# A change to a kernel

A Trainium2 kernel in raw Bass. Each change is traced through the code before it is run; then its result is given, and at the end why.

## The inputs

From the reference program:

~~~python
D_MODEL = 1024
BATCH = 1
SEQ = 256
DEPTH = 2
N_META = 16
GRID_W = 64
Q_BLOCK = 128
HEAD_DIM = 64
A_HEADS = D_MODEL // 256
A_VDIM = 2 * HEAD_DIM
B_HEADS = D_MODEL // 128
B_KV_HEADS = 2
C_HEADS = D_MODEL // 64
C_KV_HEADS = 2
WINDOW = 128
D_FF = 4 * D_MODEL
REL_BUCKETS = 32
REL_MAX_DIST = 128
REL_HEADS = A_HEADS + C_HEADS
ROPE_THETA = 10000.0
ROPE_AXIS_DIM = HEAD_DIM // 2
EPS = 1e-6
NEG_INF = -1e30
N_EVEN = (DEPTH + 1) // 2
N_ODD = DEPTH // 2
A_Q = A_HEADS * 2 * HEAD_DIM
A_K = A_HEADS * 2 * HEAD_DIM
A_V = A_HEADS * A_VDIM
B_Q = B_HEADS * HEAD_DIM
B_K = B_KV_HEADS * HEAD_DIM
B_V = B_KV_HEADS * HEAD_DIM
EVEN_SPLITS = (A_Q, A_Q + A_K, A_Q + A_K + A_V, A_Q + A_K + A_V + B_Q, A_Q + A_K + A_V + B_Q + B_K)
EVEN_IN = A_Q + A_K + A_V + B_Q + B_K + B_V
EVEN_MIX = A_HEADS * A_VDIM + B_HEADS * HEAD_DIM
C_Q = C_HEADS * HEAD_DIM
C_K = C_KV_HEADS * HEAD_DIM
ODD_SPLITS = (C_Q, C_Q + C_K)
ODD_IN = C_Q + 2 * C_K
ODD_MIX = C_HEADS * HEAD_DIM
def setup_inputs(seed=0):
    out = dict(first_inputs(seed))
    for name, value in second_inputs(seed + 1).items():
        if name != "x":
            out[name + "_2"] = value
    return out
def setup_inputs(seed=0):
    import zlib
    import numpy as np
    out = dict(_drawn_inputs(seed))
    spreads = {}
    factors = {'qk_norm': 2.93,
     'sinks': 8.0,
     'kv_norm_2': 4.58,
     'attn_norm_2': 8.0,
     'router_group_b_2': 6.098,
     'router_expert_b_2': 8.0}
    for name, (base, spread) in spreads.items():
        noise = np.random.default_rng([zlib.crc32(name.encode()), seed]).standard_normal(out[name].shape)
        drawn = base * np.exp(spread * noise) if base else spread * noise
        out[name] = __import__('jax').numpy.asarray(drawn.astype(out[name].dtype))
    for name, factor in factors.items():
        out[name] = (out[name] * factor).astype(out[name].dtype)
    return out
~~~

## The kernel

This version passes the check below. Parts that the changes do not touch are left out, as marked.

~~~python
import math
from contextlib import ExitStack
import numpy as np
import concourse.bass as bass
from concourse import mybir
F32 = mybir.dt.float32
F32R = mybir.dt.float32r
I32 = mybir.dt.int32
BF16 = mybir.dt.bfloat16
ALU = mybir.AluOpType
ACT = mybir.ActivationFunctionType
AX = mybir.AxisListType
P = 128
D = 1024
KC = D // P
META, REAL = 16, 256
# ... lines 17 to 23 left out
A_HEADS, C_HEADS = 4, 16
BUCKETS = 32
NREL = 2 * T0 - 1
TW = 416
# ... lines 28 to 39 left out
FFB = 8
NEG = -1e30
CONST = {}
_at = 0
for _name, _w in [("ident", 128), ("ones", 128), ("blk64", 128), ("rotq", 128), ("dup0", 128), ("rot0", 128),
                  ("dup1", 128), ("rot1", 128), ("rotm", 128), ("before", 128), ("iota", 128), ("cosb", T0),
                  ("sinb", T0), ("maskt", TW), ("decay", RET_H * REAL), ("cosr", REAL), ("sinr", REAL), ("cosm", REAL),
# ... lines 47 to 57 left out
DENSE = ([("in0", j) for j in IN0] + [("out0", j) for j in range(2)]
         + [("mlp0", j) for j in range(2 * FFB)]
         + [("in1", j) for j in range(3)] + [("out1", j) for j in range(2)]
         + [("mlp1", j) for j in range(2 * FFB)]
         + [("ret_in", j) for j in range(12)] + [("ret_out", j) for j in range(4)]
         + [("kv", j) for j in range(4)] + [("wq", j) for j in range(2)] + [("wo", j) for j in range(2)])
def constants():
# ... lines 65 to 105 left out
    put("maskt", np.where(np.abs(away) <= 128, 0, NEG))
# ... lines 107 to 116 left out
    first, room = np.zeros(EXPERTS, f), np.zeros(EXPERTS, f)
    for at, (step, row, rows) in enumerate(list(FIXED_ROWS) + [RANK_ROWS[r] for r in BY_PLACE]):
        first[at], room[at] = P * step + row, rows
# ... lines 120 to 130 left out
def program(nc, A, out, dbg=None):
# ... lines 132 to 139 left out
        before = {}
# ... lines 141 to 347 left out
    MLP = [dict(nu=4, nd=8, dq=2, T=T0, c0=0), dict(nu=2, nd=4, dq=1, T=REAL, c0=META)]
# ... lines 349 to 354 left out
    def mlp_full_any(l, what, b, q, parts=0):
        if what == "up" and b == 0:
            return MLP[l]["full"] + q + 1
        return mlp_full(l, what, b, q, parts) - (4 if what == "down" and b == FFB - 1 else 0)
    def mlp_tiles():
        return [("up", 0)] + [x for b in range(FFB - 1) for x in (("up", b + 1), ("down", b))] + [("down", FFB - 1)]
    def plan_mlp(l):
# ... lines 362 to 367 left out
        count["act"] += FFB * m["nu"]
        count["dve"] += FFB * m["nd"]
# ... lines 370 to 520 left out
    SW = T0 + 1
# ... lines 522 to 550 left out
    arena = sb("arena", [P, ARENA])
    ahead_b = arena[:, AHEAD_AT:AHEAD_AT + TILE]
    small = sb("small", [P, 448])
    def const(name, *dims):
        a = cst[:, CONST[name][0]:CONST[name][1]]
        return a.rearrange("p (a b) -> p a b", a=dims[0]) if dims else a
# ... lines 557 to 561 left out
    def area(n, *dims, at=None):
        a = pos[0] if at is None else at
        if at is None:
# ... lines 565 to 602 left out
    bias_c = area(C_HEADS * TW, C_HEADS, TW)
# ... lines 604 to 608 left out
    bias_m = cst[:, CONST["decay"][0] + 6 * SW:CONST["decay"][0] + 6 * SW + C_HEADS * 2 * (META + 1)].rearrange(
# ... lines 610 to 623 left out
    ro = area(16 * REAL, 16, REAL, at=0)
# ... lines 625 to 648 left out
    raw2 = area(8 * REAL, 8, REAL, at=0)
# ... lines 650 to 690 left out
    def run(a, at, n):
        return a[:, at:at + 512 * n].rearrange("p (k n) -> p k n", k=n)
# ... lines 693 to 705 left out
    sinks = tiny(16)
# ... lines 707 to 719 left out
    def query_column(q):
        return T0 - 1 + q
    def keys_of(tile_, at):
        return tile_[..., at - T0 + 1:at + 1][..., ::-1]
# ... lines 724 to 729 left out
    x_loaded, const_loaded, small_loaded = sem("x_loaded"), sem("const_loaded"), sem("small_loaded")
    oneh_loaded, tables_loaded, gains_loaded = sem("oneh_loaded"), sem("tables_loaded"), sem("gains_loaded")
    relrow_ready, relrow_saved, bias_a_loaded, bias_c_loaded = (sem("relrow_ready"), sem("relrow_saved"),
                                                               sem("bias_a_loaded"), sem("bias_c_loaded"))
# ... lines 734 to 739 left out
    bias_masked, meta_saved, least = sem("bias_masked"), sem("meta_saved"), sem("least")
# ... lines 741 to 760 left out
    def from_mlp(l):
        m = MLP[l]
        per = KC // m["nd"]
        return lambda c: (dve_drained, m["dve"] + m["nd"] * (FFB - 1) + c // per + 1)
# ... lines 765 to 788 left out
    def quarter_view(key, q):
# ... lines 790 to 794 left out
        down = name.startswith("mlp") and (j == 2 * FFB - 1 or (j > 0 and j % 2 == 0))
# ... lines 796 to 809 left out
    def _(sp):
# ... lines 811 to 816 left out
                    sp.wait_ge(*tile_free(t["after"]))
            sp.dma_start(ring[:, t["slot"], :], A["w_dense"][t["n"], :, :]).then_inc(w_full[t["slot"]], 16)
        late = CONST["decay"][0]
        def load_mlp(l):
# ... lines 821 to 827 left out
            with sp.Fori(1, FFB // 2) as i:
# ... lines 829 to 833 left out
        def load_experts(l):
# ... lines 835 to 892 left out
            load_ranked(4, four[3], 0)
            load_ranked(2, four[0], 1)
            load_ranked(5, four[1], 1)
            read_by(3, 0)
            load_ranked(6, four[2], 1)
            read_by(3, 1)
            load_ranked(7, four[3], 1)
            read_by(3, 2)
            load_ranked(0, four[0], 2)
            read_by(4, 0)
            for x, s in ((1, 3), (2, 1), (3, 4)):
                load_ranked(s, four[x], 2)
            a, b = ranked(1), ranked(11)
            load_ranked_pieces(a, 0)
            read_by(4, 1)
            load_ranked(6, b, 0)
            load_ranked(7, a, 1)
            load_ranked(2, b, 1)
            load_ranked(5, a, 2)
            c, d = ranked(2), ranked(10)
            read_by(4, 2)
            load_ranked(3, b, 2)
            load_ranked(1, c, 0)
            load_ranked(4, d, 0)
            load_ranked(0, c, 1)
            read_by(5, 0)
            load_ranked(6, d, 1)
            read_by(5, 1)
            load_ranked(2, c, 2)
            read_by(5, 2)
            load_ranked(5, d, 2)
            with sp.Fori(STEPS - 1, pairs) as p:
                e = [sp.value_load(expert_i[0:1, bass.ds(p * 2 + (x + RANKED - 2 * STEPS), 1)], min_val=0,
                                   max_val=EXPERTS - 1) for x in range(2)]
                for w in range(3):
                    sp.wait_ge(moe[l]["pe"], p * 6 + pe_read[w])
                    for x in range(2):
                        s = 3 + 4 * x if w == 0 else 3 * x + w
                        sp.dma_start(expert_slot(s),
                                     A["w_expert"][l, bass.ds(e[x] * 3 + w, 1), :, :].rearrange("a p n -> p (a n)")
                                     ).then_inc(moe_w[l][s], 16)
            return pairs
        pe_read = {0: 6 - 6, 1: 7 - 6, 2: 11 - 6}
        pairs = None
        sp.dma_start(hT[:, :, :], A["x"][:, :, :]).then_inc(x_loaded, 16)
        sp.dma_start(gain[:, :], A["gains"][:, :]).then_inc(gains_loaded, 16)
        sp.dma_start(cst[:, 0:2 * P], A["constants"][:, 0:2 * P]).then_inc(const_loaded, 16)
        for key in LOADS:
            if key == ("in0", IN0[1]):
                sp.dma_start(onehot_table, A["rel_table"][:, :]).then_inc(oneh_loaded, 16)
                sp.dma_start(onehot[:, 0:NREL], A["onehot"][:, :]).then_inc(oneh_loaded, 16)
            if key == ("in0", IN0[2]):
                sp.dma_start(cst[:, 2 * P:late], A["constants"][:, 2 * P:late]).then_inc(tables_loaded, 16)
            if key[0].startswith("mlp"):
                if key[1] == 0:
                    load_mlp(int(key[0][-1]))
                continue
            load(key, pairs)
            if key == ("ret_out", 3):
                pairs = load_experts(0)
        load_experts(1)
        for c in range(KC):
            sp.wait_ge(out_ready, c + 1)
            sp.dma_start(out[c * P:(c + 1) * P, :], xn[:, c, META:T0]).then_inc(out_saved, 16)
        sp.wait_ge(out_saved, 16 * KC)
    @block.gpsimd
    def _(pool):
        pool.wait_ge(x_loaded, 16)
        for c in range(KC):
            pool.tensor_tensor(xn[:, c, :], hT[:, c, :], hT[:, c, :], ALU.mult).then_inc(x_squared, 1)
        pool.wait_ge(relrow_ready, 1)
        pool.dma_start(A["scratch"][:, :], relrow[:, 0:NREL]).then_inc(relrow_saved, 16)
# ... lines 965 to 970 stand in the diff
            per = 4 // m["nu"]
            before = FFB * MLP[0]["nu"] if l else 0
            r2 = rms[:, 1, cols].unsqueeze(1).to_broadcast([P, per, m["T"]])
            pool.wait_ge(r_ready, INVERSE[2 * l + 1])
            def square(b, n, first=False):
                pool.wait_ge(act_drained, b * m["nu"] + (m["act"] + n + 1))
                if not first:
                    pool.wait_ge(hl_ready, b * m["nu"] + (before - m["nu"] + n + 1))
                pieces = slice(per * n, per * (n + 1))
                pool.tensor_tensor(hid[:, pieces, cols], relu[:, pieces, cols], relu[:, pieces, cols],
                                   ALU.mult).then_inc(pool_squared, 1)
                pool.wait_ge(pool_squared, b * m["nu"] + (before + n + 1))
# ... lines 983 to 991 stand in the diff
                part = squares2 if x else xn[:, :, c0:c0 + T]
                pool.wait_ge(sq_ready, sq_base[i] + 8 * x + 1)
                for c in range(1, KC):
                    pool.wait_ge(sq_ready, sq_base[i] + 8 * x + c + 1)
                    if c >= 2:
                        pool.wait_ge(folded, FOLDS[i] + 7 * x + c - 1)
                    pool.tensor_tensor(part[:, 0, :], part[:, 0, :], part[:, c, :], ALU.add).then_inc(folded, 1)
        fold(1)
        pool.wait_ge(dve_drained, uses["ob", 7]["drained"])
# ... lines 1001 to 1007 stand in the diff
            pool.tensor_copy(bias_m[:, :, t, 1:META + 1], keys_of(bias_c, at)[:, :, 0:META])
# ... lines 1009 to 1019 stand in the diff
        fold(5)
        for l, last in enumerate((("ret_out", 7), ("wo", 3))):
            pool.wait_ge(psum_full, uses[last]["full"])
            for a in (yeh[:, :], yel[:, :], oht[:, :]):
                ins = pool.memset(a.bitcast(F32), 0.0)
            ins.then_inc(moe[l]["zeroed"], 1)
            if l == 0:
                fold(7)
    @block.tensor
    def _(pe):
        def take(key):
            for e, n in uses[key]["before"].items():
                pe.wait_ge(drained[e], n)
            return psum[:, uses[key]["banks"][0], :] if len(uses[key].get("banks", [0])) == 1 else None
        def got(key):
            pe.wait_ge(drained[uses[key]["by"]], uses[key]["drained"])
        def weights(key):
            t = tile[key]
            pe.wait_ge(w_full[t["slot"]], 16 * t["load"])
            return slot(t["slot"])
        def three(o, c, k, cols, high, low, start, stop):
            pe.matmul(o, wl[:, c % 4, cols], high, start=start, stop=False)
            pe.matmul(o, wh[:, c % 4, cols], low, start=False, stop=False)
            return pe.matmul(o, wh[:, c % 4, cols], high, start=False, stop=stop)
        def keep_busy(o, n):
            for _ in range(n):
                pe.matmul(o[:, 0:REAL], const("ones"), cst[:, 0:REAL], start=True, stop=True)
        def columns(key, high, low, T, split=None, idle=0):
            o = take(key)
            keep_busy(o, idle)
            c0 = uses[key]["quarter"]
            per = 2 if T == REAL else 1
            for c in range(per):
                pe.wait_ge(wl_ready, c0 + c + 1)
                for k in range(KC):
                    if split is not None and c == 0:
                        pe.wait_ge(xl_ready, split_base[split] + (k + 1))
                    mm = three(o[:, c * T:(c + 1) * T], c0 + c, k, slice(k * P, (k + 1) * P), high[:, k, :],
                               low[:, k, :], k == 0, k == KC - 1)
                mm.then_inc(psum_full, 1)
        def opening(split, blocks, one_bank, high, low):
            b = split_base[split]
            (o0, c0), (o1, c1) = blocks
            def product(o, c, part, k, x, start=False, stop=False):
                return pe.matmul(o, part[:, c % 4, k * P:(k + 1) * P], x[:, k, :], start=start, stop=stop,
                                 skip_group_check=True)
            pe.wait_ge(wl_ready, c0 + 1)
            pe.wait_ge(wh_ready, c1 + 1)
            for k in range(KC):
                pe.wait_ge(xh_ready, b + (k + 1))
                product(o0, c0, wl, k, high, start=(k == 0))
                product(o0, c0, wh, k, high)
                product(o1, c1, wh, k, high, start=(k == 0 and not one_bank))
            for k in range(KC):
                pe.wait_ge(xl_ready, b + (k + 1))
                mm = product(o0, c0, wh, k, low, stop=(k == KC - 1))
            mm.then_inc(psum_full, 1)
            for k in range(KC):
                product(o1, c1, wh, k, low)
            pe.wait_ge(wl_ready, c1 + 1)
            for k in range(KC):
                mm = product(o1, c1, wl, k, high, stop=(k == KC - 1))
            mm.then_inc(psum_full, 1)
        def open_pair(key, high, low, split, idle=0):
            o = take(key)
            keep_busy(o, idle)
            c0 = uses[key]["quarter"]
            opening(split, [(o[:, 0:REAL], c0), (o[:, REAL:2 * REAL], c0 + 1)], True, high, low)
        def rows(key, w, first, n, x, a, b):
            o = take(key)
            for k in range(KC):
                mm = pe.matmul(o[0:b - a, 0:n], x[:, k, a:b], w[:, k, first:first + n],
# ... lines 1092 to 1235 left out
        def mlp(l):
            m = MLP[l]
            T, nu, nd, dq, c0 = m["T"], m["nu"], m["nd"], m["dq"], m["c0"]
            per = KC // nd
            base = m["quarter"]
            hbase = FFB * MLP[0]["nu"] if l else 0
# ... lines 1242 to 1246 left out
            def up(b, c, parity, first=False, second=False):
                if first:
                    where = [psum[:, 0, 0:T], psum[:, 1, 0:T] if nu == 4 else psum[:, 0, T:2 * T]]
                    opening(split, [(o, c + q) for q, o in enumerate(where)], nu == 2, xh[:, :, c0:T0], xl[:, :, c0:T0])
                for q in range(2 if first else 0, 4):
                    pe.wait_ge(wl_ready, b * 8 + (c + q + 1))
                    n = q // per
                    if not first and not (second and nu == 2) and q % per == 0:
                        pe.wait_ge(act_drained, b * nu + (m["act"] + n + 1 - 4))
                    o = psum[:, n if nu == 4 else 2 * parity + n, T * (q % per):T * (q % per) + T]
# ... lines 1257 to 1260 left out
            def down(b, c, parity, first=False):
                for n in range(nd):
# ... lines 1263 to 1267 left out
                    for x in range(per):
                        o = psum[:, 4 + n % 4, x * T:(x + 1) * T]
                        for k in range(4):
                            if n == 0 and x == 0 and (k * nu) % 4 == 0:
                                pe.wait_ge(hl_ready, b * nu + (hbase + k * nu // 4 + 1))
                            a = 256 * k + P * ((n * per + x) % 2)
                            mm = three(o, c + q, k, slice(a, a + P), hh[:, parity, k, 0:T],
                                       hl[:, parity, k, 0:T], k == 0, k == 3)
# ... lines 1276 to 1285 left out
            with pe.Fori(1, 3) as i:
# ... lines 1287 to 1289 left out
            up(FFB - 1, base - 4, 1)
            down(FFB - 2, base + 8, 0)
            down(FFB - 1, base + 4, 1)
# ... lines 1293 to 1450 left out
        for n in range(8):
            if n == 6:
                pe.wait_ge(small_loaded, 48)
# ... lines 1454 to 1470 left out
        def experts(l):
# ... lines 1472 to 1489 left out
            def scatter(done):
                for c in range(KC):
                    for high, part in enumerate((yel, yeh)):
                        mm = pe.matmul(psum[:, 4 + c // 2, REAL * (c % 2):REAL * (c % 2) + REAL],
                                       part[:, c * P:(c + 1) * P], oht[:, :], start=False, stop=done and high == 1,
# ... lines 1495 to 1535 left out
            def step(p, ranges, gates, ups, downs, first=False):
                pe.wait_ge(M["xe_act"], p + 1)
                pe.wait_ge(M["xe_dve"], p + 1)
                for g, tiles in enumerate((gates, ups)):
                    for s, loads in tiles:
                        pe.wait_ge(moe_w[l][s], loads * (64 if s == PIECED else 16))
                    w = [s for s, _ in tiles]
                    for k in range(KC):
                        mm = spread_over(ranges, w, 8, g, xe, k, slice(0, 512), k == 0, k == KC - 1)
                    mm.then_inc(M["pe"], 1)
                    if first and g == 0:
                        late_routing()
                pe.wait_ge(M["y_low"], p + 1)
                pe.wait_ge(M["oht"], p + 1)
                scatter(False).then_inc(M["pe"], 1)
                pe.wait_ge(M["hidden"], p + 1)
                if first:
                    got(("rows", l))
                    got(("slotw", l))
                for f in range(4):
                    mm = pe.transpose(psum[:, 2, f * P:(f + 1) * P], hs[:, f * P:(f + 1) * P], const("ident"))
                mm.then_inc(M["pe"], 1)
                pe.wait_ge(M["onehot"], p + 2)
                gather()
                pe.wait_ge(M["turned"], p + 1)
                for s, loads in downs:
                    pe.wait_ge(moe_w[l][s], loads * 16)
                w = [s for s, _ in downs]
                for f in range(4):
                    for half in range(2):
                        mm = spread_over(ranges, w, 4, 2 + half, hmid, f, slice(512 * half, 512 * half + 512), f == 0, f == 3)
                mm.then_inc(M["pe"], 1)
            step(0, HALVES, ((0, 1), (3, 1)), ((1, 1), (4, 1)), ((2, 1), (5, 1)), first=True)
            step(1, SMALL, ((6, 1), (7, 1), (0, 2)), ((8, 1), (3, 2), (1, 2)), ((4, 2), (2, 2), (5, 2)))
            step(2, ALONE, ((6, 2),), ((7, 2),), ((0, 3),))
            step(3, FOUR, ((8, 2), (3, 3), (1, 3), (4, 3)), ((2, 3), (5, 3), (6, 3), (7, 3)),
                 ((0, 4), (3, 4), (1, 4), (4, 4)))
            step(4, WIDE, ((8, 3), (6, 4)), ((7, 4), (2, 4)), ((5, 4), (3, 5)))
            step(5, WIDE, ((1, 5), (4, 5)), ((0, 5), (6, 5)), ((2, 5), (5, 5)))
            pe.wait_ge(route_ready, l + 1)
            pairs = pe.value_load(pairs_i[0:1, 0:1], min_val=STEPS, max_val=PAIRS)
            with pe.Fori(STEPS - 1, pairs) as p:
                step(p, HALVES, ((3, p), (7, p - 1)), ((1, p), (4, p)), ((2, p), (5, p)))
# ... lines 1579 to 1664 left out
    def _(act):
        chain = [0]
        def link(ins):
            chain[0] += 1
            ins.then_inc(act_chain, 1)
# ... lines 1670 to 1677 left out
        act.dma_start(sinks, A["sinks"][:, :]).then_inc(small_loaded, 16)
        act.dma_start(lamv, A["lam"][:, :].rearrange("p (a b) -> p a b", a=4)).then_inc(small_loaded, 16)
        act.dma_start(router[:, :, :], A["router"][:, :, :]).then_inc(small_loaded, 16)
# ... lines 1681 to 1725 left out
        def root(i):
            _, T, _, _ = NORMS[i]
# ... lines 1728 to 1767 left out
        def exponentials(s):
# ... lines 1769 to 1777 left out
            for m in range(2):
                ins = act.activation(S0[0:n, s % 3, m, :], src[0:n, m, 0:T0], ACT.Exp, bias=nm[0:n, s % 2, m:m + 1],
                                     scale=0.125 if j >= 4 else -1.0, accum_out=rsum[0:n, s % 2, m:m + 1])
            ins.then_inc(exp_done, 1)
# ... lines 1782 to 1786 left out
            a, b = QT[t]
            o = full(("turn0", s))
            o = o if j >= 4 else o.unsqueeze(1)
            M = 1 if j < 4 else 2
            for m in range(M):
                act.activation(pT[:, j % 2, 0:2, m, a:b],
                               o[:, m, 0:2 * P].rearrange("p (k q) -> p k q", k=2)[:, :, 0:b - a], ACT.Copy)
            act.activation(pT[0:META, j % 2, 2, 0:M, a:b], o[0:META, 0:M, 2 * P:2 * P + b - a],
                           ACT.Copy).then_inc(act_drained, 1)
        def square_output(h):
            if h == 0:
                act.wait_ge(qk_normed, 5)
            act.wait_ge(act_drained, uses["pv0", h]["drained"])
            act.activation(sub_sq[:, (h + 2) % 4, :], xn[:, h, :], ACT.Square).then_inc(subsq_ready, 1)
        for s in range(N0 + 5):
            if s in BLOCK0:
                stay_ahead(BLOCK0[s])
            if s in HALF0:
                stay_ahead(("oa", HALF0[s]))
            if s < N0:
                exponentials(s)
            if s == 0:
                act.wait_ge(lam_prod, 1)
                act.activation(lam2, lam2, ACT.Exp).then_inc(lam_exp, 1)
            if s in TURN_V0:
                values_turned(TURN_V0[s])
            if s == SPLIT0:
                act.wait_ge(psum_full, uses["va", 3]["full"])
                split_input("att0", 4, xn[:, 4:8, :], xh[:, 4:8, :],
                            lambda c: (act_drained, uses["pv0", 4 + c]["drained"]))
            if pv0(s - 1) is not None and pv0(s - 1) < 4:
                square_output(pv0(s - 1))
            for h in SUBLN0.get(s, ()):
                drain(("subln", h), sub_rms[:, h, :], lambda o: o[:, 0:T0], ACT.Sqrt, bias=eps[:, 0:1], scale=1.0 / P)
            for h in HIGH0.get(s, ()):
                act.wait_ge(sub_done, h + 1)
                act.activation(xh[:, h, :], xn[:, h, :], ACT.Copy).then_inc(xh_ready, 1)
            if 2 <= s < N0 + 2:
                turned0(s - 2)
            if pv0(s) is not None:
                drain(("pv0", pv0(s)), xn[:, pv0(s), :], lambda o: o[:, 0:T0])
        act.wait_ge(sub_done, 4)
        act.activation(xh[:, 3, :], xn[:, 3, :], ACT.Copy).then_inc(xh_ready, 1)
        for n in range(8):
            stay_ahead(("ob", n))
        def mlp(l):
            m = MLP[l]
            T, nu = m["T"], m["nu"]
            pieces = 4 // nu
            name = f"mlp{l}"
            hbase = FFB * MLP[0]["nu"] if l else 0
            def split(x, i):
                key = (name, x // 4)
                act.wait_ge(w_full[tile[key]["slot"]], i * 16 + 16 * tile[key]["load"])
                act.wait_ge(psum_full, mlp_read(l, x - 4, i))
                act.activation(split_view(wh, key, m["quarter"] + x), quarter_view(key, x % 4),
                               ACT.Copy).then_inc(wh_ready, 1)
            def relu_piece(b, q, parity, first=False):
                if q % pieces != pieces - 1:
                    return
                n = q // pieces
                act.wait_ge(psum_full, m["full"] + q + 1 if first else mlp_full(l, "up", b, q))
                if not first:
                    act.wait_ge(hid_ready, b * nu + (hbase + n + 1 - nu))
                bk = n if nu == 4 else 2 * parity + n
                act.activation(relu[:, pieces * n:pieces * (n + 1), 0:T],
                               psum[:, bk, 0:pieces * T].rearrange("p (c t) -> p c t", c=pieces),
                               ACT.Relu).then_inc(act_drained, 1)
            def high(b, n, parity, first=False):
                if n >= nu:
                    return
                act.wait_ge(hid_ready, b * nu + (hbase + n + 1))
                if not first:
# ... lines 1860 to 1880 stand in the diff
                    step(i * 2 + x, x, lambda q: split(4 + 8 * x + q + AHEAD, i))
            done[0] = m["quarter"] + 4 + 8 * (FFB - 2) + AHEAD
            step(FFB - 2, 0, static(FFB - 2))
            for q in range(4):
                split_weights(m["quarter"] + 60 + q + 1 + AHEAD)
        spread(1, (psum_full, uses["ob", 7]["full"]), uses["ob", 7]["quarter"] + 1)
        mlp(0)
        spread(2, (psum_full, read[uses["kc", 0]["quarter"] - 1]), uses["kc", 0]["quarter"])
        root(2)
        stay_ahead(("vc", 0))
        stay_ahead(("qc", 0))
        o = full(("vturn1", 0))
        act.activation(vc[:, 0:2, :], o[:, 0:2 * P].rearrange("p (k d) -> p k d", k=2), ACT.Copy)
        act.activation(vc[0:META, 2, :], o[0:META, 2 * P:3 * P], ACT.Copy).then_inc(act_drained, 1)
        stay_ahead(("qc", 1))
        for s in range(N1 + 3):
            if s in BLOCK1:
                stay_ahead(("qc", BLOCK1[s]))
            if s in HALF1:
                stay_ahead(("out1a", HALF1[s]))
            if s == N1:
                stay_ahead(("out1", 0))
            if s < N1:
                act.wait_ge(dve_drained, uses["score1", s]["drained"])
                for m in range(2):
                    ins = act.activation(S1[:, s % 3, m, :], S1[:, s % 3, m, :], ACT.Exp, bias=nm[:, s % 2, m:m + 1],
                                         scale=-1.0, accum_out=rsum[:, s % 2, m:m + 1])
                ins.then_inc(exp_done, 1)
            for c in SPLIT1.get(s, ()):
                act.wait_ge(act_drained, uses["pv1", c]["drained"])
                act.wait_ge(psum_full, uses["qc", 7]["full"])
                act.activation(xh[:, c, META:T0], xn[:, c, META:T0], ACT.Copy).then_inc(xh_ready, 1)
            if 2 <= s < N1 + 2:
                j, t = UNITS1[s - 2]
                o = full(("turn1", s - 2))
                act.activation(pT1[:, j % 2, :, 0:2, t * P:t * P + P],
                               o[:, :, 0:2 * P].rearrange("p m (k q) -> p m k q", k=2), ACT.Copy)
                act.activation(pT1[0:META, j % 2, :, 2, t * P:t * P + P], o[0:META, :, 2 * P:3 * P],
                               ACT.Copy).then_inc(act_drained, 1)
            if pv1(s) is not None:
                drain(("pv1", pv1(s)), xn[:, pv1(s), META:T0], lambda o: o[:, 0:REAL])
        act.wait_ge(act_drained, uses["pv1", 7]["drained"])
        act.activation(xh[:, 7, META:T0], xn[:, 7, META:T0], ACT.Copy).then_inc(xh_ready, 1)
        for n in range(4):
            stay_ahead(("out1", n))
        spread(3, (psum_full, uses["out1", 3]["full"]), uses["out1", 3]["quarter"] + 1)
        mlp(1)
        spread(5, (psum_full, read[uses["ret_qk", 0]["quarter"] - 1]), uses["ret_qk", 0]["quarter"])
        for n in range(8):
            stay_ahead(("ret_qk", n))
            if n == 2:
                act.wait_ge(sum_full, SUMS[5])
                o = psum[:, uses["norm", 5]["banks"][0], :]
                act.wait_ge(both_summed, 1)
                act.activation(rms[:, 0, 0:REAL], rms[:, 0, 0:REAL], ACT.Sqrt).then_inc(both_summed, 1)
                act.activation(rms4, o[:, 0:REAL], ACT.Sqrt, bias=eps[:, 0:1], scale=1.0 / D).then_inc(sum_drained, 1)
        for j in range(4):
            stay_ahead(("ret_v", j))
            drain(("ret_v", j), rv[:, :, 512 * j:512 * j + 512], lambda o: o)
        def silu(n):
            act.wait_ge(gate_scaled, n + 1)
            act.activation(rg[:, 2 * n:2 * n + 2, :], rg[:, 2 * n:2 * n + 2, :], ACT.Silu).then_inc(gate_done, 1)
        def gated(g):
            act.wait_ge(ret_y, g + 1)
            for c in range(4 * g, 4 * g + 4):
                act.activation(yh[:, c, :], ro[:, c, :], ACT.Copy).then_inc(xh_ready, 1)
        for n in range(8):
            stay_ahead(("ret_g", n))
            if 1 <= n <= RET_H:
                if n >= 2:
                    act.wait_ge(ret_scaled, n - 1)
                drain(("ret_sq", n - 1), rms[:, 0, 0:REAL], lambda o: o[:, 0:REAL], ACT.Sqrt, bias=eps[:, 0:1],
                      scale=1.0 / 512)
# ... lines 1954 to 1980 left out
        def experts(l):
# ... lines 1982 to 2003 left out
            with act.Fori(0, pairs) as p:
# ... lines 2005 to 2041 left out
        for s in range(HEADS2 + 3):
            if s in FILL2 and FILL2[s][0] != "mv":
                stay_ahead(FILL2[s])
            if s < HEADS2:
                act.wait_ge(dve_drained, uses["mscore", s]["drained"])
                for t, (a, b) in enumerate(((0, P), (P, 384))):
                    ins = act.activation(mS[:, s % 3, a:b], mS[:, s % 3, a:b], ACT.Exp, bias=nm[:, s % 2, t:t + 1],
                                         scale=-1.0, accum_out=rsum[:, s % 2, t:t + 1])
                ins.then_inc(mexp, 1)
# ... lines 2051 to 2068 left out
    def _(v):
        chain = [0]
        def link(ins):
            chain[0] += 1
            ins.then_inc(dve_chain, 1)
# ... lines 2074 to 2091 left out
        def low(name, c, src, high, dst):
            v.wait_ge(xh_ready, split_base[name] + c + 1)
            v.tensor_tensor(dst[:, c, :], src[:, c, :], high[:, c, :].bitcast(F32), ALU.subtract).then_inc(xl_ready, 1)
# ... lines 2095 to 2108 left out
        def mean_square(i):
            T = NORMS[i][1]
# ... lines 2111 to 2182 left out
        v.wait_ge(small_loaded, 48)
# ... lines 2184 to 2187 left out
        def maxima(s):
# ... lines 2189 to 2197 left out
            b = keys_of(bias_a[0:n, j, :], query_column(QT[t][0]))
            for m in range(2):
                ins = v.tensor_tensor_reduce(out=S0[0:n, s % 3, m, :], in0=o[0:n, m, 0:T0], in1=b, scale=-0.125,
                                             scalar=-NEG, op0=ALU.add, op1=ALU.min, accum_out=nm[0:n, par, m:m + 1])
            ins.then_inc(dve_drained, 1)
# ... lines 2203 to 2227 left out
                            o[:, 0:per * T].rearrange("p (c t) -> p c t", c=per), ALU.add).then_inc(dve_drained, 1)
        for s in range(N0 + 5):
            if s < N0:
                maxima(s)
            if 1 <= s <= N0:
                weigh0(s - 1)
            if s == 2:
                v.wait_ge(lam_exp, 1)
                link(v.tensor_tensor(neg_lam, lam2[:, 1:2], lam2[:, 0:1], ALU.subtract))
                link(v.tensor_scalar(neg_lam, neg_lam, -(0.8 - 0.6 * math.exp(0.0)), None, ALU.add))
                v.wait_ge(bias_a_loaded, 16)
            if s + 1 in ROT0:
                normalize(ROT0[s + 1])
            if s in ROT0:
                rope_queries(ROT0[s])
            if s in BLOCK0:
                stay_ahead(BLOCK0[s])
                evict(BLOCK0[s])
            if s == SPLIT0:
                for k in range(4, 8):
                    low_output(k)
            for k in HIGH0.get(s, ()):
                low_output(k)
            for h in SUBLN0.get(s, ()):
                subnorm(h)
            if s in HALF0:
                stay_ahead(("oa", HALF0[s]))
                residual(("oa", HALF0[s]), HALF0[s], 1, T0, 0)
        low_output(3)
        for n in range(8):
            if n == 0:
                stay_ahead(("ob", 0))
            v.wait_ge(dve_drained, uses["oa", n]["drained"])
            residual(("ob", n), n, 1, T0, 0)
            stay_ahead(("ob", n))
        def mlp(l):
            m = MLP[l]
            T, nu, nd, dq, c0 = m["T"], m["nu"], m["nd"], m["dq"], m["c0"]
            pieces = KC // nd
            name = f"mlp{l}"
            hbase = FFB * MLP[0]["nu"] if l else 0
            def split(x, i):
                key = (name, x // 4)
                c = m["quarter"] + x
                v.wait_ge(wh_ready, i * 16 + (c + 1))
                v.tensor_tensor(split_view(wl, key, c), quarter_view(key, x % 4), split_view(wh, key, c).bitcast(F32),
                                ALU.subtract).then_inc(wl_ready, 1)
            def low_hidden(b, n, parity):
                if n >= nu:
                    return
                v.wait_ge(hh_ready, b * nu + (hbase + n + 1))
                piece = slice(n * 4 // nu, (n + 1) * 4 // nu)
                v.tensor_tensor(hl[:, parity, piece, 0:T], hid[:, piece, 0:T], hh[:, parity, piece, 0:T].bitcast(F32),
                                ALU.subtract).then_inc(hl_ready, 1)
            def sums(b, q, last=False):
                for x in range(dq):
                    n = dq * q + x
                    v.wait_ge(psum_full, mlp_full_any(l, "down", b, q, dq - 1 - x) if last
                              else mlp_full(l, "down", b, q, dq - 1 - x))
                    v.wait_ge(dve_drained, b * nd + (m["dve"] + n - nd + 1))
                    h = hT[:, pieces * n:pieces * (n + 1), c0:T0]
                    v.tensor_tensor(h, h, psum[:, 4 + n % 4, 0:pieces * T].rearrange("p (c t) -> p c t", c=pieces),
                                    ALU.add).then_inc(dve_drained, 1)
            def step(b, parity, ahead):
                for q in range(4):
                    ahead(q)
                for q in range(4):
                    ahead(4 + q)
                    low_hidden(b + 1, q, 1 - parity)
                    sums(b, q)
            def static(b):
                return lambda q: split_weights(m["quarter"] + 4 + 8 * b + q + 1 + AHEAD)
# ... lines 2300 to 2305 stand in the diff
            with v.Fori(1, 3) as i:
                for x in range(2):
                    step(i * 2 + x, x, lambda q: split(4 + 8 * x + q + AHEAD, i))
            done[0] = m["quarter"] + 4 + 8 * (FFB - 2) + AHEAD
            step(FFB - 2, 0, static(FFB - 2))
            for q in range(4):
                split_weights(m["quarter"] + 60 + q + 1 + AHEAD)
                sums(FFB - 1, q, last=True)
        spread("norm1", 0, T0, 1)
        mlp(0)
        spread("norm2", 0, T0, 2)
        for x in range(2):
            ins = v.memset(kc[:, x, 0:1], 0.0)
        ins.then_inc(zero_col, 1)
        stay_ahead(("kc", 0))
        v.wait_ge(sum_drained, SUMS[2])
        v.reciprocal(rms[:, 1, :], rms[:, 0, :]).then_inc(r_ready, 1)
        v.wait_ge(r_ready, INVERSE[2])
        v.tensor_tensor(kcraw, full(("kc", 0))[:, 0:T0], rms[:, 1, :], ALU.mult).then_inc(dve_drained, 1)
        stay_ahead(("vc", 0))
        v.tensor_tensor(vcraw, full(("vc", 0))[:, 0:T0], rms[:, 1, :], ALU.mult).then_inc(dve_drained, 1)
        for x in range(2):
            v.tensor_copy(kc[:, x, 1:SW], full(("kdup1", x))[:, 0:T0]).then_inc(dve_drained, 1)
        def evict1(j):
            stay_ahead(("qc", j))
            v.tensor_tensor(qc[:, j, :], full(("qc", j))[:, 0:REAL], rms[:, 1, META:T0], ALU.mult).then_inc(dve_drained, 1)
        def weigh1(s):
            par = s % 2
            v.wait_ge(exp_done, N0 + s + 1)
            link(v.reciprocal(rinv[:, par, :], rsum[:, par, :]))
            v.tensor_tensor(S1[:, s % 3, :, 1:SW], S1[:, s % 3, :, 1:SW],
                            rinv[:, par, :].unsqueeze(2).to_broadcast([P, 2, T0]), ALU.mult).then_inc(probs_ready, 1)
        evict1(0)
        evict1(1)
        for s in range(N1 + 3):
            if s < N1:
                o = full(("score1", s))
                if s >= 3:
                    v.wait_ge(psum_full, uses["turn1", s - 3]["full"])
                j, t = UNITS1[s]
                if t == 0:
                    v.wait_ge(bias_masked, 2 * (j // 2) + 2)
                at = query_column(META + P * t)
                for m in range(2):
                    ins = v.tensor_tensor_reduce(out=S1[:, s % 3, m, 0:META + 1], in0=o[:, m, 0:META + 1],
                                                 in1=bias_m[:, 2 * j + m, t, :], scale=-0.125, scalar=-NEG, op0=ALU.add,
                                                 op1=ALU.min, accum_out=nms[:, s % 2, m:m + 1])
                ins.then_inc(least, 1)
                v.wait_ge(least, s + 1)
                for m in range(2):
                    ins = v.tensor_tensor_reduce(out=S1[:, s % 3, m, META + 1:SW], in0=o[:, m, META + 1:SW],
                                                 in1=keys_of(bias_c[:, 2 * j + m, :], at)[:, META:T0], scale=-0.125,
                                                 scalar=nms[:, s % 2, m:m + 1], op0=ALU.add, op1=ALU.min,
                                                 accum_out=nm[:, s % 2, m:m + 1])
                ins.then_inc(dve_drained, 1)
            if 1 <= s <= N1:
                weigh1(s - 1)
            if s in BLOCK1:
                evict1(BLOCK1[s])
            for c in SPLIT1.get(s, ()):
                low("att1", c, xn[:, :, META:T0], xh[:, :, META:T0], xl[:, :, META:T0])
            if s in HALF1:
                n = HALF1[s]
                stay_ahead(("out1a", n))
                residual(("out1a", n), 2 * n, 2, REAL, META)
            if s == N1:
                stay_ahead(("out1", 0))
        low("att1", 7, xn[:, :, META:T0], xh[:, :, META:T0], xl[:, :, META:T0])
        for n in range(4):
            v.wait_ge(dve_drained, uses["out1a", n]["drained"])
            residual(("out1", n), 2 * n, 2, REAL, META)
            stay_ahead(("out1", n))
        spread("norm3", META, REAL, 3)
# ... lines 2379 to 2484 left out
        def experts(l):
            M = moe[l]
            v.tensor_copy(rank_w[:, 0, :], const("before"))
# ... lines 2488 to 2490 left out
            v.wait_ge(small_loaded, 48)
# ... lines 2492 to 2496 left out
            for tt in range(2):
                ins = v.scalar_tensor_tensor(out=lg[:, tt, :], in0=o[:, 20 * tt:20 * tt + 20], scalar=rtok[:, tt:tt + 1],
                                             in1=rbias[l], op0=ALU.mult, op1=ALU.add)
            ins.then_inc(dve_drained, 1)
# ... lines 2501 to 2512 left out
            for kk in range(2):
                ins = v.tensor_tensor(m16[:, kk, :, :].rearrange("p a (g e) -> p a g e", g=4), by_t[:, kk, :, 1:5, :],
                                      group.unsqueeze(3).to_broadcast([P, 2, 4, 4]), ALU.mult)
            link(ins)
# ... lines 2517 to 2528 left out
            def compare(at):
                return v.tensor_tensor(eq4, iota, flat(at).unsqueeze(2).to_broadcast([P, 4, P]), ALU.is_equal)
            def one_hots(at):
                by_k = eq4.rearrange("p (t k) s -> p t k s", t=2)
                v.tensor_tensor(oh, by_k[:, :, 0, :], by_k[:, :, 1, :], ALU.add).then_inc(M["onehot"], 1)
                return v.tensor_scalar(gpw, at, -float(P), None, ALU.add)
# ... lines 2535 to 2617 left out
            def loop_link(ins, p, n):
                ins.then_inc(M["chain"], 1)
                v.wait_ge(M["chain"], p * 4 + (n + 1))
            with v.Fori(0, pairs) as p:
# ... lines 2622 to 2675 left out
        for s in range(HEADS2 + 3):
            if s < HEADS2:
# ... lines 2678 to 2680 left out
                for t, (a, b) in enumerate(((0, P), (P, 384))):
                    ins = v.tensor_tensor_reduce(out=mS[:, s % 3, a:b], in0=o[:, a:b], in1=const("causal")[:, a:b],
                                                 scale=-float(P) ** -0.5, scalar=-NEG, op0=ALU.add, op1=ALU.min,
                                                 accum_out=nm[:, s % 2, t:t + 1])
                ins.then_inc(dve_drained, 1)
# ... lines 2686 to 2718 left out
def kernel(**inputs):
# ... lines 2720 to 2723 left out
    def mlp(l):
        up = _tiles(a["w_up"][l])
        down = [_flat(a["w_down"][l][512 * j:512 * j + 512])[None] for j in range(FFB)]
        dense.append(up[0:1])
        for j in range(FFB - 1):
# ... lines 2729 to 2748 left out
    arrays = {
# ... lines 2750 to 2756 left out
        "sinks": np.broadcast_to(a["sinks"][0][None], (P, C_HEADS)),
# ... lines 2758 to 2774 left out
~~~

## The check

Each version is built for the chip and then run in the instruction-level simulator with its race detector on. The run must end, and the outputs must be finite and agree with the reference within bounds. A version can fail by a data race, a semaphore race, a deadlock, NaN or inf, wrong values, a read of memory that it has not written, or a refusal by the build. The simulator fills memory that was never written with NaN and refuses most reads of bytes that still belong to an earlier tile.

## Change 1, to the kernel above

~~~diff
--- before.py
+++ after.py
@@ -965,6 +965,10 @@
         pool.wait_ge(relrow_saved, 16)
         src = bass.AP(A["scratch"].tensor, 0, [[1, P], [NREL, A_HEADS], [1, TW]])
         pool.dma_start(bias_a, src).then_inc(bias_a_loaded, 16)
+        def mask_edge(x):
+            edge = bias_c[:, 4 * (x // 2):4 * (x // 2) + 4, META + REAL * (x % 2):META + REAL * (x % 2) + P]
+            pool.tensor_tensor(edge, edge, const("maskt")[:, META + REAL * (x % 2):META + REAL * (x % 2) + P].unsqueeze(1)
+                               .to_broadcast([P, 4, P]), ALU.add).then_inc(bias_masked, 1)
         def squares(l):
             m = MLP[l]
             cols = slice(0, m["T"])
@@ -983,9 +987,17 @@
                 pool.tensor_tensor(hid[:, pieces, cols], hid[:, pieces, cols], r2, ALU.mult).then_inc(hid_ready, 1)
             for n in range(m["nu"]):
                 square(0, n, first=True)
-            with pool.Fori(1, FFB) as b:
-                for n in range(m["nu"]):
-                    square(b, n)
+            if l == 0:
+                pool.wait_ge(bias_c_loaded, 16)
+                for b in range(1, FFB):
+                    for n in range(m["nu"]):
+                        square(b, n)
+                    for x in ((0, 1) if b == 1 else (b,)):
+                        mask_edge(x)
+            else:
+                with pool.Fori(1, FFB) as b:
+                    for n in range(m["nu"]):
+                        square(b, n)
         def fold(i):
             c0, T, _, _ = NORMS[i]
             for x in range(2 if i == 5 else 1):
@@ -1001,7 +1013,6 @@
         src = bass.AP(A["scratch"].tensor, A_HEADS * NREL, [[1, P], [NREL, C_HEADS], [1, TW]])
         pool.dma_start(bias_c, src).then_inc(bias_c_loaded, 16)
         squares(0)
-        pool.wait_ge(bias_c_loaded, 16)
         pool.wait_ge(small_loaded, 48)
         for t in range(2):
             at = query_column(META + P * t)
@@ -1009,11 +1020,6 @@
             ins = pool.tensor_scalar(bias_m[:, :, t, 0:1], sinks.unsqueeze(2), 8.0, None, ALU.mult)
         ins.then_inc(meta_saved, 1)
         pool.wait_ge(meta_saved, 1)
-        for j in range(4):
-            for a in (META, META + REAL):
-                edge = bias_c[:, 4 * j:4 * j + 4, a:a + P]
-                pool.tensor_tensor(edge, edge, const("maskt")[:, a:a + P].unsqueeze(1).to_broadcast([P, 4, P]),
-                                   ALU.add).then_inc(bias_masked, 1)
         fold(2)
         fold(3)
         squares(1)
@@ -1860,21 +1866,26 @@
                     act.wait_ge(psum_full, mlp_full(l, "down", b - 2, 3))
                 piece = slice(pieces * n, pieces * (n + 1))
                 act.activation(hh[:, parity, piece, 0:T], hid[:, piece, 0:T], ACT.Copy).then_inc(hh_ready, 1)
-            def step(b, parity, ahead, first=False):
+            def step(b, parity, ahead):
                 for q in range(4):
                     ahead(q)
                     relu_piece(b + 1, q, 1 - parity)
                 for q in range(4):
                     ahead(4 + q)
-                    high(b + 1, q, 1 - parity, first)
+                    high(b + 1, q, 1 - parity)
             def static(b):
                 return lambda q: split_weights(m["quarter"] + 4 + 8 * b + q + 1 + AHEAD)
             for q in range(4):
                 split_weights(m["quarter"] + q + 1 + AHEAD)
                 relu_piece(0, q, 0, first=True)
-            for n in range(nu):
-                high(0, n, 0, first=True)
-            step(0, 0, static(0), first=True)
+            ahead = static(0)
+            for q in range(4):
+                ahead(min(q + 1, 3))
+                high(0, q, 0, first=True)
+                relu_piece(1, q, 1)
+            for q in range(4):
+                ahead(4 + q)
+                high(1, q, 1, True)
             step(1, 1, static(1))
             with act.Fori(1, 3) as i:
                 for x in range(2):
@@ -2300,6 +2311,7 @@
             split_weights(m["quarter"] + 4 + AHEAD)
             mean_square(2 * l + 1)
             for n in range(nu):
+                static(0)(min(n + 1, 3))
                 low_hidden(0, n, 0)
             step(0, 0, static(0))
             step(1, 1, static(1))
~~~

### Trace

1. Hunks in order.
 - Pool, new `mask_edge(x)`: in-place add on `bias_c` heads 4*(x//2)..+4, columns 16..143 (x even) or 272..399 (x odd), with `maskt`; increments `bias_masked`.
 - Pool `squares`: for l == 0, a wait on `bias_c_loaded`, the loop over b unrolled, and masks 0 and 1 after b=1, then mask b after each b.
 - Pool after `squares(0)`: the wait on `bias_c_loaded` goes.
 - Pool after `meta_saved`: the old mask loop goes.
 - ACT `mlp`: `high(0, q)` interleaved with `relu_piece(1, q)`, and weight splits brought forward; touches `hh`, `relu`, `wh`.
 - DVE `mlp`: `static(0)(min(n + 1, 3))` before each `low_hidden(0, n)`; touches `wl`, `hl`.

2. Does the mask set stay complete? The calls are x = 0, 1 at b=1, then 2, 3, ..., 7: eight increments. The old loop ran j = 0..3 with a = 16, 272, which is the same order. The largest DVE wait is `2 * (j // 2) + 2` with j=7, giving 8. The count closes.

3. Can the Pool wait on `bias_c_loaded` hang? The DMA is issued by the Pool itself just before `squares(0)`, after `pool.wait_ge(dve_drained, uses["ob", 7]["drained"])`. Nothing in that DMA needs mlp0, so the wait is met. `square(1, n)` then waits for `act_drained` 4 + act + n + 1 and `hl_ready` n + 1. The second is the low half of block 0, which needs the first squares but none of block 1's. No cycle starts here.

4. ACT order, l=0 (nu=4, pieces=1). Trip q=0: `ahead(1)`, `high(0,0)` on `hid_ready` 1, then `relu_piece(1,0)` on `hid_ready` 4+0+1-4 = 1 and on the `psum_full` of up(1). Up(1) needs `act_drained` of `relu_piece(0, n)` ("m["act"] + n + 1" at b=1), already issued, and split weights. `mlp_tiles` puts up(1) ahead of down(0), so up(1) does not wait for `hl`. DVE calls the same `static(0)` before `low_hidden`, so `wl` follows `wh`. Last trip q=3: `ahead(3)` repeats the q=2 call; `done` appears to make that a no-op, though `split_weights` is left out. The second loop runs `ahead(4+q)` and `high(1,q,1,True)`, as `step(0, ...)` did. AHEAD and the exact split waits are not printed. No cycle shows in the printed lines.

5. l=1 (nu=2, pieces=2): `relu_piece(1,1)` is n=0, waits `hid_ready` hbase+1, after `high(0,1)`; q=3 is n=1, waits hbase+2. `high` returns for q of 2 and 3. The counts agree.

6. Does early ReLU overwrite `relu` while the Pool reads it? `hid_ready` n+1 comes from the second Pool product, which follows the wait on `pool_squared` of the first, the reader. Does the Pool overwrite `hid` while ACT or DVE reads it? `square(1, n)` waits for `hl_ready` n+1, whose increment follows both reads of that piece. Both close.

7. Is `maskt` loaded in time? It lies in the `tables_loaded` part. The first mask comes after `square(1, ...)`, deep in mlp0, after the rotary work that reads tables from the same DMA. Pool has no direct wait on `tables_loaded`; the chain through `act_drained` and `hl_ready` makes it plausible.

8. What waits went with the old block? DVE reads `bias_m` behind `bias_masked`. That semaphore used to imply `meta_saved`, since the masks came after `pool.wait_ge(meta_saved, 1)`. It no longer does. Is `bias_m` still ordered? `fold(2)` follows the `meta_saved` wait on the Pool, and DVE waits `sum_drained` SUMS[2] before `kc`. The norm-2 sum should rest on that fold; PE's lines for it are left out. This probably closes.

9. `bias_m` is filled by `pool.tensor_copy(bias_m[:, :, t, 1:META + 1], keys_of(bias_c, at)[:, :, 0:META])`. This used to run before the masks and now runs after them. Do the columns meet? T0 = 272. For t=0, at = 271+16 = 287; `keys_of` takes columns 16..287 reversed, so the first 16 are columns 287 down to 272. The odd masks cover 272..399. They overlap in 272..287 for all 16 heads. For t=1, at = 415, columns 415..400, no overlap.

10. What value lands there? A `bias_c` entry is scratch at p + c, so the distance is p + c - 271 (the definition of `away` is left out, but the table's use fixes it this way). At c=287 it is p+16, above 128 from p=113. So queries with p >= 113 of t=0 would take NEG for some meta keys that the earlier order left unmasked. The sum stays finite: -1e30 * -0.125 = 1.25e29, whose exponential under ACT's `scale=-1.0` is 0, and the sink column stays. This alone gives wrong values, up to 15 meta keys lost on about 15 queries.

11. Is the new read-after-write ordered? The last mask is `mask_edge(7)`, heads 12..15, columns 272..399, at the end of b=7. The next Pool lines are `pool.wait_ge(small_loaded, 48)` and the t=0 copy, which reads columns 272..287 of heads 12..15. No wait on `bias_masked` stands between. Masks 1, 3 and 5 are followed by later Pool products with waits on `pool_squared`; mask 7 has none after it. `small_loaded` is increments by ACT's DMAs and says nothing of the mask.

12. Does same-engine order cover this? The language's rules say same-engine waits are often required. The Trainium skill's page on GPSIMD says completion of an instruction gates only what waits on its semaphore; its stale-read warning is for partitions another core wrote, and here each core reads its own partitions, so silicon may be safe. A detector that goes by semaphores is another matter. This kernel waits on its own Pool increments everywhere: `pool_squared` between the two products on the same `hid` pieces, `folded` inside `fold`, and `meta_saved` between the copy's read and the masks' write. All of those are same-partition dependencies on one engine. The new pair is the only one without a wait.

13. Weighing. The unordered write of `mask_edge(7)` and read of the copy is present on every schedule and is met during the run, before the outputs are compared. If same-queue Pool order were accepted, the wrong meta bias of step 10 would remain and appear at the comparison. The forecast is a data race on `bias_c`, with wrong values as the fallback.

Verdict before the run: it fails with a data race (chance of passing: 4 in 100).

### Result

The version failed with a data race.

~~~text
RaceCondition: Single-core race (core 0)
READ(arena) without proper synchronization with prior op WRITE(arena) which is Pool instruction #95, but this READ is only synchronized with Pool instructions through #93.
Prior Instruction I-1488 :  PL TensorTensor out=[dt.float32@arena_set+5264:[[13312, 128], [416, 4], [1, 128]]] in=[dt.float32@arena_set+5264:[[13312, 128], [416, 4], [1, 128]], dt.float32@constants_sb_set+2224:[[5010, 128], [0, 4], [1, 128]]] op=AluOpType.add  update:S[bias_masked]++1
Current Instruction I-1490 :  PL TensorCopy wait:S[small_loaded]>=48 out=[dt.float32@constants_sb_set+4007:[[5010, 128], [34, 16], [1, 16]]] in=[dt.float32@arena_set+287:[[13312, 128], [416, 16], [-1, 16]]] 
~~~

## Trying a fix

Steps 9 to 11 found this fault: Pool write #95 (I-1488, `mask_edge(7)`, arena+5264) overlaps the `tensor_copy` I-1490 at arena+287, synchronized only through #93. A wait alone leaves step 10's wrong values. Columns 272 to 287 must be masked after `meta_saved`, and counted by DVE; step 8's ordering returns.

~~~diff
--- before.py
+++ after.py
@@ -967,7 +967,8 @@
         pool.dma_start(bias_a, src).then_inc(bias_a_loaded, 16)
         def mask_edge(x):
-            edge = bias_c[:, 4 * (x // 2):4 * (x // 2) + 4, META + REAL * (x % 2):META + REAL * (x % 2) + P]
-            pool.tensor_tensor(edge, edge, const("maskt")[:, META + REAL * (x % 2):META + REAL * (x % 2) + P].unsqueeze(1)
-                               .to_broadcast([P, 4, P]), ALU.add).then_inc(bias_masked, 1)
+            a, b = META + (META + REAL) * (x % 2), META + P + REAL * (x % 2)
+            edge = bias_c[:, 4 * (x // 2):4 * (x // 2) + 4, a:b]
+            pool.tensor_tensor(edge, edge, const("maskt")[:, a:b].unsqueeze(1).to_broadcast([P, 4, b - a]),
+                               ALU.add).then_inc(bias_masked, 1)
         def squares(l):
             m = MLP[l]
@@ -1014,4 +1015,5 @@
         pool.dma_start(bias_c, src).then_inc(bias_c_loaded, 16)
         squares(0)
+        pool.wait_ge(bias_masked, 8)
         pool.wait_ge(small_loaded, 48)
         for t in range(2):
@@ -1021,4 +1023,7 @@
         ins.then_inc(meta_saved, 1)
         pool.wait_ge(meta_saved, 1)
+        edge = bias_c[:, :, T0:T0 + META]
+        pool.tensor_tensor(edge, edge, const("maskt")[:, T0:T0 + META].unsqueeze(1).to_broadcast([P, C_HEADS, META]),
+                           ALU.add).then_inc(bias_masked, 1)
         fold(2)
         fold(3)
@@ -2357,5 +2362,5 @@
                 j, t = UNITS1[s]
                 if t == 0:
-                    v.wait_ge(bias_masked, 2 * (j // 2) + 2)
+                    v.wait_ge(bias_masked, 9)
                 at = query_column(META + P * t)
                 for m in range(2):
~~~

The early masks now leave columns 272 to 287 alone, and the wait for 8 orders them before the copies. The ninth add masks those columns after `meta_saved`, and DVE waits for all nine, which also orders its reads of `bias_m`. No new memory is used. The remaining risks are a left-out wait on `bias_masked` and a fault in the reordered second MLP that this race hid; step 5 found its counts sound, so passing is likely. Chance of passing: 85 in 100.

The patched version passed the check.

The run confirms that the patched order is accepted and the outputs agree; the patched version was not run on a chip. The patch cures the fault: the copies again read unmasked entries. `pool.wait_ge(bias_masked, 8)` is likely more order than needed, as the split masks miss the copied columns; no run tested it alone. That a wait without the split would leave wrong values rests on step 10, whose definition of `away` is left out, and was not run either. Given up: the early masking of columns 272 to 287, and DVE's per-group waits.

## Why change 1 failed

The deciding rule is the message's: a read needs synchronization with the earlier write of its bytes, even on one Pool queue. Before the change the copy came first, and `pool.wait_ge(meta_saved, 1)` stood before the masks.

On a chip both operands start at partition 0, so each core reads what it wrote itself, and the stale-read warning for other cores does not apply. The harm there is the value copied, which is wrong if the left-out `away` is what step 10 takes it to be.

The trace in hindsight. The forecast was right, and step 11 decided it, down to the reported pair. The wrong values of step 10 were not run, because the race came first; the patched version keeps the copied columns unmasked until `meta_saved`. Step 4 rested on the left-out `split_weights` and AHEAD; the patched version keeps that interleaving and the run ended, so it brings no deadlock in the simulator. Step 7 left `maskt` to the chain through `act_drained` and `hl_ready`; no race showed there. Step 8's argument rested on left-out PE lines; in the patched version the ninth increment of `bias_masked` follows the wait on `meta_saved`, and DVE waits for nine, so the order no longer rests on them.

To carry over. When in-place writes on a Pool queue are moved ahead of another Pool instruction, check whether that instruction reads the overwritten columns, which value it should see, and whether a semaphore wait still separates the two.
